# A change to a kernel

A Trainium2 kernel in Tile. Each change is traced through the code before it is run; then its result is given, and at the end why.

## The inputs

From the reference program:

~~~python
D_MODEL = 1024
BATCH = 1
SEQ = 1024
DEPTH = 2
PLE_DIM = 256
SB_HEADS = 8
SB_HEAD_DIM = 64
SB_WIDTH = SB_HEADS * SB_HEAD_DIM
RW_HEADS = 8
RW_HEAD_DIM = 64
RW_WIDTH = RW_HEADS * RW_HEAD_DIM
RW_DECAY_LORA = 64
RW_AAA_LORA = 64
RW_GATE_LORA = 160
RW_GN_EPS = 64e-5
RW_IN = 3 * RW_WIDTH + RW_DECAY_LORA + RW_AAA_LORA + RW_GATE_LORA
HYB_IN = 3 * SB_WIDTH + RW_IN
HYB_OUT = SB_WIDTH + RW_WIDTH
MLA_HEADS = 16
MLA_NOPE = 64
MLA_ROPE = 32
MLA_V = 64
MLA_Q_RANK = 384
MLA_KV_RANK = 256
MLA_DOWN = MLA_Q_RANK + MLA_KV_RANK + MLA_ROPE
ROPE_THETA = 10000.0
FFN_DIM = 2816
CONV_WIDTH = 3
Q_BLOCK = 128
NORM_EPS = 1e-6
N_EVEN = (DEPTH + 1) // 2
N_ODD = DEPTH // 2
kernel_name = "hybrid_sb_rwkv7_mla_convglu"
F32 = jnp.float32
~~~

The reference program's inputs, by name, type and shape:

~~~text
x: float32 [1, 1024, 1024]
p: float32 [2, 1, 1024, 256]
positions: int32 [1, 1024]
attn_norm: float32 [2, 1024]
ffn_norm: float32 [2, 1024]
ffn_w_in: float32 [2, 1024, 5632]
ffn_conv_w: float32 [2, 3, 2816]
ffn_conv_b: float32 [2, 2816]
ffn_w_out: float32 [2, 2816, 1024]
ple_w_proj: float32 [2, 256, 1024]
ple_norm: float32 [2, 1024]
ple_gate_norm: float32 [2, 1024]
ple_w_gate: float32 [2, 1024, 1024]
hyb_w_in: float32 [1, 1024, 3360]
hyb_w_out: float32 [1, 1024, 1024]
rw_mu: float32 [1, 1824]
rw_w0: float32 [1, 512]
rw_w2: float32 [1, 64, 512]
rw_a0: float32 [1, 512]
rw_a2: float32 [1, 64, 512]
rw_g2: float32 [1, 160, 512]
rw_k_k: float32 [1, 512]
rw_k_a: float32 [1, 512]
rw_r_k: float32 [1, 8, 64]
rw_ln_w: float32 [1, 512]
rw_ln_b: float32 [1, 512]
mla_w_down: float32 [1, 1024, 672]
mla_q_norm: float32 [1, 384]
mla_kv_norm: float32 [1, 256]
mla_w_uq: float32 [1, 384, 1536]
mla_w_ukv: float32 [1, 256, 2048]
mla_w_o: float32 [1, 1024, 1024]
final_norm: float32 [1024]
~~~

## The kernel

This version passes the check below. Parts that the changes do not touch are left out, as marked.

~~~python
from contextlib import ExitStack
import numpy as np
import concourse.bacc as bacc
import concourse.bass as bass
import concourse.tile as tile
from concourse import mybir
from concourse.bass_utils import run_bass_kernel_spmd
from concourse.masks import make_identity
F32 = mybir.dt.float32
R = mybir.dt.float32r
I32 = mybir.dt.int32
BF = mybir.dt.bfloat16
AF = mybir.ActivationFunctionType
OP = mybir.AluOpType
AX = mybir.AxisListType
PSUM = bass.MemoryType.PSUM
P = 128
S = 1024
D = 1024
KD = D // P
BW = 512
NBLK = S // BW
FFN = 2816
NFT = FFN // P
NORM_EPS = 1e-6
GN_EPS = 64e-5
HEADS = 8
# ... lines 28 to 34 stand in the diff
MLA_H = 16
QR = 384
KVR = 256
ROPE_HALF = 16
MLA_SCALE = 1.0 / float(np.sqrt(96.0))
COLS = {}
def _col_layout():
    at = 0
    for name, n in (
        ("attn_norm0", 8), ("attn_norm1", 8), ("ffn_norm0", 8), ("ffn_norm1", 8),
        ("ple_norm0", 8), ("ple_norm1", 8), ("ple_gate_norm0", 8), ("ple_gate_norm1", 8),
        ("final_norm", 8),
# ... lines 47 to 57 left out
class Trunk:
    def __init__(self, ctx, tc, t):
        self.ctx, self.tc, self.nc, self.t = ctx, tc, tc.nc, t
    def constants(self):
        nc, tc = self.nc, self.tc
        cp = self.ctx.enter_context(tc.tile_pool(reuse_waits="tile", name="const", bufs=1))
# ... lines 64 to 74 left out
        self.causal, self.before = [cp.tile([P, P], BF, name=n) for n in ("causal", "before")]
# ... lines 76 to 81 left out
    def sumsq_step(self, pool, acc, src, first):
        nc = self.nc
        if first:
            nc.scalar.activation(out=acc, in_=src, func=AF.Square)
        else:
            sq = pool.tile([P, BW], F32, name="sq", bufs=2)
            nc.scalar.activation(out=sq, in_=src, func=AF.Square)
            nc.vector.tensor_tensor(out=acc, in0=acc, in1=sq, op=OP.add)
    def rms_from(self, pool, psum, acc, n, out):
        nc = self.nc
        ps = psum.tile([P, BW], F32, name="mm")
        nc.tensor.matmul(ps, lhsT=self.ones, rhs=acc, start=True, stop=True)
# ... lines 94 to 96 left out
    def root(self, pool, psum, acc, n, tag="sd", bufs=2):
        nc, g = self.nc, BW // P
        ps = psum.tile([P, BW], F32, name="mm")
        for i in range(g):
            nc.tensor.matmul(ps[:, i:i + 1], lhsT=acc[:, i * P:(i + 1) * P], rhs=self.ones[:, 0:1], start=True, stop=True)
# ... lines 102 to 108 left out
    def spread(self, psum, diag):
        r = psum.tile([P, BW], F32, name="mm")
        self.nc.tensor.matmul(r, lhsT=self.ones, rhs=diag, start=True, stop=True)
        return r
    def split(self, hi, lo, src, eng=None):
        nc = self.nc
        nc.scalar.copy(out=hi, in_=src)
        (eng or nc.gpsimd).tensor_tensor(out=lo, in0=src, in1=hi, op=OP.subtract)
    def split_scaled(self, hi, lo, src, g):
        nc = self.nc
        nc.scalar.activation(out=hi, in_=src, func=AF.Copy, scale=g)
        nc.vector.scalar_tensor_tensor(out=lo, in0=src, scalar=g, in1=hi, op0=OP.mult, op1=OP.subtract)
    def weights(self, wp, src, kt, m, tag="", rawbufs=None, bufs=None):
        nc = self.nc
        raw = wp.tile([P, kt, m], F32, name="wraw" + tag, bufs=rawbufs or self.wbufs[0])
        nc.sync.dma_start(out=raw, in_=src)
        bufs = bufs or self.wbufs[1]
        hi = wp.tile([P, kt, m], R, name="whi" + tag, bufs=bufs)
        lo = wp.tile([P, kt, m], R, name="wlo" + tag, bufs=bufs)
        self.split(hi, lo, raw)
        return hi, lo
    def mm3(self, ps, terms, first=True, last=True, part=None):
        nc = self.nc
        seq = []
        for (wh, wl), (xh, xl) in terms:
            seq += [[(wh, xh), (wh, xl), (wl, xh)], [(wh, xh), (wl, xh)], [(wh, xl)]][0 if part is None else 1 + part]
        for i, (w, x) in enumerate(seq):
            nc.tensor.matmul(ps, lhsT=w, rhs=x, start=first and i == 0, stop=last and i == len(seq) - 1)
    def fetch(self, wp, job, bufs=None):
        src, kt, m, evac = job
        kp = min(kt, 4)
        return [(k, kp, self.weights(wp, src[:, k:k + kp], kp, m, rawbufs=bufs, bufs=bufs)) for k in range(0, kt, kp)]
    def linears(self, wp, pm, xs, jobs, major=False, before=None, between=None, ws=None, lo_last=False):
        ws = ws or [self.fetch(wp, job) for job in jobs]
        blocks = [[b] for b in range(NBLK)] if major or len(jobs) > 1 else [range(NBLK)]
        for bl in blocks:
            psums = [{} for job in jobs]
            parts = (0, 1) if lo_last and bl[0] < lo_last else (None,)
            for part in parts:
                for n, ((src, kt, m, evac), pieces) in enumerate(zip(jobs, ws)):
# ... lines 149 to 151 left out
                    for b in bl:
                        if part != 1:
                            ps[b] = pm.tile([P, BW], F32, name="mm")
                    for i, (k0, kp, (wh, wl)) in enumerate(pieces):
                        for b in bl:
                            xh, xl = xs[b]
                            self.mm3(ps[b][:m], [((wh[:, k], wl[:, k]), (xh[:, k0 + k], xl[:, k0 + k])) for k in range(kp)],
                                     first=i == 0 and part != 1, last=i == len(pieces) - 1 and part != 0, part=part)
            for b in bl:
                if before:
                    before(b)
                for (src, kt, m, evac), ps in zip(jobs, psums):
                    evac(b, ps[b])
    def operand(self, pool):
        return [(pool.tile([P, KD, BW], R, name="xh", bufs=NBLK), pool.tile([P, KD, BW], R, name="xl", bufs=NBLK))
                for b in range(NBLK)]
    def norm_split(self, pool, psum, h, xs, gname, row):
        accs, rb = [], []
        for b, (xh, xl) in enumerate(xs):
            bs = slice(b * BW, (b + 1) * BW)
            for k in range(KD):
                self.split_scaled(xh[:, k], xl[:, k], h[:, k, bs], self.col(gname, k))
        for b in range(NBLK):
            bs = slice(b * BW, (b + 1) * BW)
            acc = row.tile([P, BW], F32, name="row")
            for k in range(KD):
                self.sumsq_step(pool, acc, h[:, k, bs], k == 0)
            accs.append(acc)
        def rms(b):
            rb.append(row.tile([P, BW], F32, name="row"))
            self.rms_from(pool, psum, accs[b], D, rb[b])
        return rb, rms
# ... lines 184 to 194 stand in the diff
        nc, t = self.nc, self.t
        def job(f):
            def ev(b, ps):
                bs = slice(b * BW, (b + 1) * BW)
                nc.vector.tensor_tensor(out=h[:, f, bs], in0=h[:, f, bs], in1=ps, op=OP.add)
            return t[name][f], KD, P, ev
        jobs = [job(f) for f in range(KD)]
        ws = [self.fetch(self.wp, j) for j in jobs[:3]]
        xs = self.operand(self.xp)
        for b, (xh, xl) in enumerate(xs):
            for k in range(KD):
                self.split(xh[:, k], xl[:, k], o[k][b], eng=nc.vector)
        load_h(h)
        self.in_groups(xs, jobs, ws=ws, lo_last=True)
    def in_groups(self, xs, jobs, head=3, tail=3, before=None, last=(None, None), ws=None, lo_last=False):
        n = len(jobs)
        cuts = [0, head] + list(range(head + 1, n - tail + 1)) + [n]
        for a, b in zip(cuts, cuts[1:]):
            if a < b:
                at_end = last if b == n else (None, None)
                self.linears(self.wp, self.pm, xs, jobs[a:b], before=at_end[0] if a else before, between=at_end[1],
                             ws=None if a else ws, lo_last=lo_last and a == 0)
    def conv_glu(self, h, layer):
        nc, t = self.nc, self.t
        wp, sp, pm = self.wp, self.sp, self.pm
        w_in, w_out = t["ffn_w_in"], t["ffn_w_out"]
        xs = self.operand(self.xp)
        rb, rms = self.norm_split(sp, pm, h, xs, f"ffn_norm{layer}", self.row)
        group = 2
        def gate_up(i):
            gt = sp.tile([P, 2 + S], F32, name="gt")
            nc.vector.memset(gt[:, 0:2], 0.0)
            mh = [self.block_tile(0, R) for b in range(NBLK)]
            ml = [self.block_tile(1, R) for b in range(NBLK)]
            def gate(b, ps):
                nc.vector.tensor_tensor(out=gt[:, 2 + b * BW:2 + (b + 1) * BW], in0=ps, in1=rb[b], op=OP.mult)
            def up(b, ps):
# ... lines 232 to 235 left out
                nc.scalar.activation(out=c0, in_=gt[:, o + 2:o + 2 + BW], func=AF.Identity,
                                     scale=self.col(f"conv_w{layer}2", i), bias=self.col(f"conv_b{layer}", i))
                nc.vector.scalar_tensor_tensor(out=c0, in0=gt[:, o + 1:o + 1 + BW], scalar=self.col(f"conv_w{layer}1", i),
                                               in1=c0, op0=OP.mult, op1=OP.add)
                nc.vector.scalar_tensor_tensor(out=c0, in0=gt[:, o:o + BW], scalar=self.col(f"conv_w{layer}0", i),
# ... lines 241 to 243 left out
                self.split(mh[b], ml[b], u)
            return (w_in[layer, NFT + i], KD, P, gate), (w_in[layer, i], KD, P, up), (mh, ml)
        for c in range(NFT // group):
            todo, ms = [], []
            for i in range(c * group, (c + 1) * group):
                g, u, m = gate_up(i)
                todo += [g, u]
                ms.append(m)
            if c == 0:
                self.linears(wp, pm, xs, todo[:3], before=rms)
                todo = todo[3:]
            for job in todo:
                self.linears(wp, pm, xs, [job])
            ws = []
            for i in range(c * group, (c + 1) * group):
                src = w_out[layer, i * P:(i + 1) * P, :].rearrange("p (f m) -> p f m", m=P)
                ws.append([self.weights(wp, src[:, f:f + 4], 4, P) for f in (0, 4)])
            for b in range(NBLK):
                bs = slice(b * BW, (b + 1) * BW)
                for f in range(KD):
                    ps = pm.tile([P, BW], F32, name="mm")
# ... lines 265 to 294 stand in the diff
        sp, pm = self.sp, self.pm
        e = [[self.block_tile(b) for b in range(NBLK)] for f in range(KD)]
        eacc = [self.row.tile([P, BW], F32, name="row") for b in range(NBLK)]
        for b in range(NBLK):
            bs = slice(b * BW, (b + 1) * BW)
            nc.sync.dma_start(out=eacc[b], in_=self.ed[layer][:, KD, bs])
            for f in range(KD):
                nc.sync.dma_start(out=e[f][b], in_=self.ed[layer][:, f, bs])
        xs = self.operand(self.xp)
        rb, rms = self.norm_split(sp, pm, h, xs, f"ple_gate_norm{layer}", self.row)
        eb = []
        def before(b):
            rms(b)
            eb.append(self.row.tile([P, BW], F32, name="row"))
            self.rms_from(sp, pm, eacc[b], D, eb[b])
        def job(f):
            def ev(b, ps):
# ... lines 312 to 315 left out
                nc.vector.scalar_tensor_tensor(out=e[f][b], in0=e[f][b], scalar=self.col(f"ple_norm{layer}", f),
# ... lines 317 to 319 left out
            return t["ple_w_gate"][layer, f], KD, P, ev
        self.in_groups(xs, [job(f) for f in range(KD)], before=before, last=last)
    def ple_old(self, h, layer, last=(None, None)):
        nc, t = self.nc, self.t
        wp, sp, pm = self.wp, self.sp, self.pm
        ph = [sp.tile([P, S], R, name="ph", tag="gt") for k in range(2)]
        pl = [[sp.tile([P, BW], R, name="pl", tag=("u", "c0")[k]) for b in range(NBLK)] for k in range(2)]
        for b in range(NBLK):
            bs = slice(b * BW, (b + 1) * BW)
            for k in range(2):
                praw = wp.tile([P, BW], F32, name="praw", tag="wraw", bufs=self.wbufs[0])
                nc.sync.dma_start(out=praw, in_=t["p"][layer, :, k, bs])
                self.split(ph[k][:, bs], pl[k][b], praw)
        e = [[self.block_tile(b) for b in range(NBLK)] for f in range(KD)]
        eacc = [self.row.tile([P, BW], F32, name="row") for b in range(NBLK)]
        for f in range(KD):
            wh, wl = self.weights(wp, t["ple_w_proj"][layer, f], 2, P)
            for b in range(NBLK):
                bs = slice(b * BW, (b + 1) * BW)
                ps = pm.tile([P, BW], F32, name="mm")
                self.mm3(ps, [((wh[:, k], wl[:, k]), (ph[k][:, bs], pl[k][b])) for k in range(2)])
                nc.scalar.copy(out=e[f][b], in_=ps)
                self.sumsq_step(sp, eacc[b], e[f][b], f == 0)
        xs = self.operand(self.xp)
        rb, rms = self.norm_split(sp, pm, h, xs, f"ple_gate_norm{layer}", self.row)
        eb = []
        def before(b):
            rms(b)
            eb.append(self.row.tile([P, BW], F32, name="row"))
            self.rms_from(sp, pm, eacc[b], D, eb[b])
        def job(f):
            def ev(b, ps):
# ... lines 352 to 355 left out
                nc.vector.scalar_tensor_tensor(out=e[f][b], in0=e[f][b], scalar=self.col(f"ple_norm{layer}", f),
# ... lines 357 to 359 left out
            return t["ple_w_gate"][layer, f], KD, P, ev
        self.in_groups(xs, [job(f) for f in range(KD)], before=before, last=last)
    def final(self, out):
        nc, sp, pm = self.nc, self.sp, self.pm
        acc, scaled, diag = {}, {}, {}
        def sums(h, b):
            bs = slice(b * BW, (b + 1) * BW)
            acc[b], scaled[b] = sp.tile([P, BW], F32, name="facc", tag="c0"), []
            for k in range(KD):
                self.sumsq_step(sp, acc[b], h[:, k, bs], k == 0)
                scaled[b].append(self.block_tile(b))
                nc.scalar.activation(out=scaled[b][k], in_=h[:, k, bs], func=AF.Copy, scale=self.col("final_norm", k))
        def root(b):
            diag[b] = self.root(sp, pm, acc[b], D)
        def scale(b, pool=()):
            r = self.spread(pm, diag[b])
            if pool:
                rs = self.wp.tile([P, BW], F32, name="rs", tag="wraw", bufs=self.wbufs[0])
# ... lines 378 to 385 left out
    def rope_tables(self, sp, cosb, sinb, ssgn):
# ... lines 387 to 390 left out
        for bits in (7, 9, 11):
            step = 2.0 ** (np.floor(np.log2(left)) - bits)
            c = np.floor(left / step) * step
            parts.append(float(c))
            left -= c
        parts.append(float(np.float32(left)))
        half_pi = sp.tile([P, 1], F32, name="half_pi", bufs=1)
        nc.vector.memset(half_pi, float(np.pi / 2))
        for b in range(NBLK):
# ... lines 400 to 416 left out
    def mla_front(self, ctx, h, close_h):
        nc, tc, t = self.nc, self.tc, self.t
        wp, sp, pm, row = self.wp, self.sp, self.pm, self.row
        cosb, sinb = [sp.tile([P, S], F32, name=n, tag="gt") for n in ("cosb", "sinb")]
        ssgn = [self.block_tile(b) for b in range(NBLK)]
        self.rope_tables(sp, cosb, sinb, ssgn)
        xs = self.operand(self.xp)
        rb, rms = self.norm_split(sp, pm, h, xs, "attn_norm1", row)
        close_h()
        cp = ctx.enter_context(tc.tile_pool(reuse_waits="tile", name="mla_c", bufs=1, side="right"))
        qn = [cp.tile([P, 3, S], R, name=f"qn{i}") for i in range(2)]
        kvn = [cp.tile([P, 2, S], R, name=f"kvn{i}") for i in range(2)]
        krope = [self.block_tile(b, R) for b in range(NBLK)]
        def down(c, accs, f, src):
# ... lines 431 to 433 left out
            return t["mla_w_down"][src], KD, P, ev
        lat = []
        for nt in (3, 2):
            lat.append(([[self.block_tile(b) for b in range(NBLK)] for f in range(nt)],
                        [row.tile([P, BW], F32, name="row") for b in range(NBLK)]))
        def rotated(b, ps):
            bs = slice(b * BW, (b + 1) * BW)
            kr = self.block_tile(b)
# ... lines 442 to 447 left out
            self.split(krope[b][64:96], krope[b][96:128], t1[64:96], eng=nc.vector)
        def latent_norm(i, b, r):
            c, dst, gname = lat[i][0], (qn, kvn)[i], ("q_norm", "kv_norm")[i]
            bs = slice(b * BW, (b + 1) * BW)
            for f in range(len(c)):
                nc.vector.scalar_tensor_tensor(out=c[f][b], in0=c[f][b], scalar=self.col(gname, f),
                                               in1=r, op0=OP.mult, op1=OP.mult)
                self.split(dst[0][:, f, bs], dst[1][:, f, bs], c[f][b], eng=nc.vector if i else None)
        (cq, aq), (ckv, akv) = lat
        qrope = tc.dram_tile([2, MLA_H, 2 * ROPE_HALF, S], F32, name="qrope")
        products, rotate = self.mla_rope(qn, cosb, sinb, qrope)
        self.linears(wp, pm, xs, [down(cq, aq, f, f) for f in range(3)], before=rms)
        self.linears(wp, pm, xs, [(t["mla_w_down"][5], KD, P, rotated)])
        for b in range(NBLK):
            r = row.tile([P, BW], F32, name="row")
            self.rms_from(sp, pm, aq[b], QR, r)
            latent_norm(0, b, r)
        self.linears(wp, pm, xs, [down(ckv, akv, 0, 3)])
# ... lines 466 to 471 stand in the diff
        last = products(1, 1)
# ... lines 473 to 479 stand in the diff
        def products(b, g):
            bs = slice(b * BW, (b + 1) * BW)
            pr = []
            for j in range(2):
                wh, wl = self.weights(wp, t["mla_w_uq"][8 + 2 * g + j], 3, P)
                pr.append(pm.tile([P, BW], F32, name="mm"))
                self.mm3(pr[j], [((wh[:, k], wl[:, k]), (qn[0][:, k, bs], qn[1][:, k, bs])) for k in range(3)])
            return pr
        def rotate(b, g, pr):
            bs = slice(b * BW, (b + 1) * BW)
            a = [sp.tile([P, BW], F32, name=f"ra{j}", tag=("u", "c0")[j % 2]) for j in range(4)]
            nc.vector.tensor_tensor(out=a[0], in0=pr[0], in1=cosb[:, bs], op=OP.mult)
            nc.vector.tensor_tensor(out=a[1], in0=pr[0], in1=sinb[:, bs], op=OP.mult)
            nc.vector.tensor_tensor(out=a[2], in0=pr[1], in1=sinb[:, bs], op=OP.mult)
            nc.vector.tensor_tensor(out=a[3], in0=pr[1], in1=cosb[:, bs], op=OP.mult)
            nc.vector.tensor_tensor(out=a[0], in0=a[0], in1=a[2], op=OP.subtract)
            nc.vector.tensor_tensor(out=a[1], in0=a[1], in1=a[3], op=OP.add)
            for j in range(2):
                xh = self.block_tile(0, R)
                xl = self.block_tile(1, R)
                self.split(xh, xl, a[j])
# ... lines 501 to 511 stand in the diff
            pm = ctx.enter_context(tc.tile_pool(reuse_waits="tile", name="at_p", bufs=NP, space=PSUM))
            ps_ = ctx.enter_context(tc.tile_pool(reuse_waits="tile", name="at_ps", bufs=6 - NP, space=PSUM))
            po = ctx.enter_context(tc.tile_pool(reuse_waits="tile", name="at_po", bufs=2, space=PSUM))
            mask = cp.tile([P, BW], F32, name="mask")
            nc.vector.memset(mask, 0.0)
            nc.gpsimd.affine_select(out=mask[:, BW - P:], in_=mask[:, BW - P:], pattern=[[-1, P]], base=0,
                                    channel_multiplier=1, compare_op=OP.is_ge, fill=-1e30)
# ... lines 519 to 528 stand in the diff
                    for tt in range(KD):
                        ts = slice(tt * P, (tt + 1) * P)
                        ps = pm.tile([P, BW], F32, name="mm")
                        self.mm3(ps[:, :256], [((kvn[0][:, k, ts], kvn[1][:, k, ts]), (wh[:, k], wl[:, k])) for k in range(2)])
                        nc.scalar.copy(out=v[:, tt], in_=ps[:, :256])
                    vg[p // 2] = v
                qh = [qp.tile([P, S], R, name="qh") for e in range(2)]
                ql = [qp.tile([P, S], R, name="ql") for e in range(2)]
                ki = [2 * (p % 2) + e for e in range(2)]
                for e in range(2):
                    for i, dst in enumerate((qh, ql)):
                        nc.sync.dma_start(out=dst[e][64:96].bitcast(F32), in_=qrope[i, 2 * p + e])
                for ((wh, wl), kt, src, dh, dl) in ((ws[1], 2, kvn, [kh[i] for i in ki], [kl[i] for i in ki]),
                                                    (ws[2], 3, qn, qh, ql)):
                    for b in range(NBLK):
                        bs = slice(b * BW, (b + 1) * BW)
                        ps = pm.tile([P, BW], F32, name="mm")
                        self.mm3(ps, [((wh[:, k], wl[:, k]), (src[0][:, k, bs], src[1][:, k, bs])) for k in range(kt)])
# ... lines 547 to 550 left out
                for e in range(2):
                    mx = sp.tile([P, 8, 2], F32, name="mx")
                    nm = sp.tile([P, 8], F32, name="nm")
                    for i in range(8):
                        for c in range(i // 4 + 1):
                            n = BW if c < i // 4 else (i % 4 + 1) * P
                            ps = pm.tile([P, BW], F32, name="mm") if p else ps_.tile([P, BW], F32, name="s")
                            nc.tensor.matmul(ps[:, :n], lhsT=qh[e][0:96, i * P:(i + 1) * P], rhs=kh[ki[e]][0:96, c * BW:c * BW + n],
                                             start=True, stop=True)
                            if c < i // 4:
                                nc.vector.tensor_reduce(out=mx[:, i, 1:2], in_=ps[:, :n], axis=AX.X, op=OP.max)
                            else:
# ... lines 563 to 568 stand in the diff
                    nc.tensor.transpose(out=pt[:8, :P], in_=nm, identity=self.ident)
                    nmr = sp.tile([P, P], R, name="nmr")
                    nc.scalar.activation(out=nmr[:8], in_=pt[:8, :P], func=AF.Copy, scale=-1.0)
                    nc.sync.dma_start(out=qh[e][96:97, :].bitcast(F32).rearrange("o (i c) -> o i c", c=P), in_=nmr[:8].bitcast(F32))
                q[p] = (qh, ql, ki)
            def attend(p):
                qh, ql, ki = q[p]
                v = vg[p // 2]
                for b in range(NBLK):
                    nj = 4 * (b + 1)
                    op_ = po.tile([P, BW], F32, name="o")
                    acc = [sp.tile([P, BW], F32, name=f"acc{e}") for e in range(2)]
                    w0, late = [None, None], []
                    def product(j, off, n, ws):
                        for e in range(2):
                            vc = ((2 * p + e) % 4) * 64
                            nc.tensor.matmul(op_[64 * e:64 * e + 64, off:], lhsT=v[:, j, vc:vc + 64], rhs=ws[e][:, :n],
                                             start=j == 0, stop=j == nj - 1)
                    for j in range(nj):
# ... lines 588 to 591 left out
                        ws = []
                        for e in range(2):
# ... lines 594 to 604 left out
                            elif j == 1:
                                if off:
                                    nc.gpsimd.tensor_copy(out=acc[e][:, :off], in_=w0[e][:, :off])
                                eng.tensor_tensor(out=acc[e][:, off:], in0=w0[e][:, off:], in1=w[:, :n], op=OP.add)
                            else:
                                eng.tensor_tensor(out=acc[e][:, off:], in0=acc[e][:, off:], in1=w[:, :n], op=OP.add)
                            ws.append(w)
                        late.append((j, off, n, ws))
                        if len(late) > LATE:
                            product(*late.pop(0))
                    while late:
                        product(*late.pop(0))
                    den = pm.tile([P, BW], F32, name="mm")
                    for e in range(2):
                        nc.tensor.matmul(den[64 * e:64 * e + 64], lhsT=self.ones[:, :64], rhs=acc[e], start=True, stop=True)
                    rec = sp.tile([P, BW], F32, name="rec")
# ... lines 621 to 643 stand in the diff
        nc, tc, t = self.nc, self.tc, self.t
        self.hc = c = {}
        c["omu"] = cp.tile([P, 19], F32, name="omu")
        at = COLS["mu_r"][0]
        nc.vector.tensor_scalar(out=c["omu"][:, :15], in0=self.cols[:, at:at + 15], scalar1=-1.0, scalar2=1.0, op0=OP.mult, op1=OP.add)
        at = COLS["k_a"][0]
        nc.vector.tensor_scalar(out=c["omu"][:, 15:], in0=self.cols[:, at:at + 4], scalar1=-1.0, scalar2=1.0, op0=OP.mult, op1=OP.add)
        c["block"] = cp.tile([P, P], F32, name="block")
        nc.vector.memset(c["block"], 0.0)
        nc.vector.memset(c["block"][0:64, 0:64], 1.0)
        nc.vector.memset(c["block"][64:128, 64:128], 1.0)
        c["centre"] = cp.tile([P, P], F32, name="centre")
# ... lines 656 to 667 left out
        self.hd = {n: tc.dram_tile(s, F32, name=n) for n, s in (
            ("rv", tok), ("qq", tok), ("bk", tok), ("rho", tok[:1] + tok[2:]), ("xt", tok[:1] + tok[2:]), ("vr", tok[:1] + tok[2:]),
            ("at", tok[:1] + tok[2:]), ("sq", tok), ("sk", tok), ("sv", tok[:1] + tok[2:]),
            ("gate", tok[:1] + tok[2:]), ("bv", tok[:1] + tok[2:]))}
    def hybrid(self, h, load_h, close_h, open_blocks):
        with ExitStack() as ctx:
            self.hybrid_in(ctx.enter_context(self.tc.tile_pool(reuse_waits="tile", name="hconst", bufs=1)), h, load_h, close_h)
            open_blocks()
            o = [[self.block_tile(b) for b in range(NBLK)] for k in range(KD)]
            self.hybrid_mix(o)
        return o
    def hybrid_in(self, cp, h, load_h, close_h):
        nc, tc, t = self.nc, self.tc, self.t
        with ExitStack() as ctx, ExitStack() as c_start:
            xp = ctx.enter_context(tc.tile_pool(reuse_waits="tile", name="hy_x", bufs=1))
            wp = ctx.enter_context(tc.tile_pool(reuse_waits="tile", name="hy_w", bufs=2))
            sp = ctx.enter_context(tc.tile_pool(reuse_waits="tile", name="hy_s", bufs=1))
            pm = ctx.enter_context(tc.tile_pool(reuse_waits="tile", name="hy_p", bufs=4, space=PSUM))
            pk = ctx.enter_context(tc.tile_pool(reuse_waits="tile", name="hy_pk", bufs=1, space=PSUM))
            pa = ctx.enter_context(tc.tile_pool(reuse_waits="tile", name="hy_pa", bufs=2, space=PSUM))
            row = ctx.enter_context(tc.tile_pool(reuse_waits="tile", name="hy_row", bufs=4))
            self.wbufs = 2, 3, 1
            xs = self.operand(xp)
            lora = xp.tile([P, S], F32, name="lora")
            start = c_start.enter_context(tc.tile_pool(reuse_waits="tile", name="hy_0", bufs=2, side="right"))
            early = [(t["hyb_w_in"][n], KD, P, None) for n in (0, 2 + 3 * PAIRS, 3 + 3 * PAIRS)]
            ws = []
            for b in range(NBLK):
                ws += [self.fetch(start, job, 6) for job in (early[1:] if b else early[:1])]
                load_h(h, b)
            rb, rms = self.norm_split(sp, pm, h, xs, "attn_norm0", row)
            self.hybrid_constants(cp)
            hc, hd = self.hc, self.hd
            hc["keep"] = xp.tile([P, BW // CH, CH], F32, name="keep")
            nc.vector.memset(hc["keep"], 1.0)
            nc.vector.memset(hc["keep"][:, :, 0:1], 0.0)
            hc["wa"] = xp.tile([P, 512], F32, name="wa")
            nc.sync.dma_start(out=hc["wa"], in_=t["rw_wa"])
            def mixed(src, m, mu, omu, done):
                pf = sp.tile([P, 1 + S], F32, name="pf", bufs=1)
                nc.vector.memset(pf[:m, 0:1], 0.0)
                def ev(b, ps):
                    o = b * BW
                    nc.vector.tensor_tensor(out=pf[:m, 1 + o:1 + o + BW], in0=ps[:m], in1=rb[b][:m], op=OP.mult)
                    part = sp.tile([P, BW], F32, name="part", tag="sq", bufs=2)
# ... lines 713 to 716 left out
                return src, KD, m, ev
            def stick(p, j, pool):
                name = ("sq", "sk", "sv")[j]
                def ev(b, ps):
                    bs = slice(b * BW, (b + 1) * BW)
                    st = pool.tile([P, BW], F32, name="st", bufs=2)
                    nc.vector.scalar_tensor_tensor(out=st, in0=ps, scalar=0.125 if name == "sq" else 1.0, in1=rb[b],
# ... lines 724 to 731 left out
                    else:
                        hl = [pool.tile([P, BW], R, name="st" + x) for x in "hl"]
                        self.split(hl[0], hl[1], st)
                        for i in range(2):
                            nc.sync.dma_start(out=hd[name][p, i, :, bs], in_=hl[i].bitcast(F32))
                return t["hyb_w_in"][2 + 3 * PAIRS + 3 * p + j], KD, P, ev
            self.linears(start, pm, xs, [
                mixed(t["hyb_w_in"][0], P, self.col("mu_l"), hc["omu"][:, 12:13], lambda b: lora[:, b * BW:(b + 1) * BW]),
                stick(0, 0, start), stick(0, 1, start)], before=rms, ws=ws)
            nc.scalar.activation(out=lora[0:64], in_=lora[0:64], func=AF.Tanh)
            c_start.close()
            close_h()
            tp = ctx.enter_context(tc.tile_pool(reuse_waits="tile", name="hy_t", bufs=1, side="right"))
            side = []
            def one(job):
                self.linears(wp, pm, xs, [job])
                if side and next(side[0], side) is side:
                    side.pop(0)
            tiles, rates, prep = {}, {}, {}
            def proj(p, j):
                name, off = ("r", "k", "v")[j], 4 * j
                got = tiles[p, name] = []
                def done(b):
                    got.append(tp.tile([P, BW], F32, name="x" + name, bufs=2 if name == "v" else 4))
                    return got[-1]
                one(mixed(t["hyb_w_in"][1 + 3 * p + j], P, self.col("mu_" + name, p), hc["omu"][:, off + p:off + p + 1], done))
            def begin(p, b):
                prep[p, b] = self.rwkv_prepare(tp, pk, pa, p, b, *rates[p][b], *[tiles[p, n][b] for n in "vrk"])
                next(prep[p, b])
            def end(p, b):
                next(prep[p, b], None)
            gates = [[], []]
            def gate_proj(j):
                m = (P, 32)[j]
                def done(b):
                    gates[j].append(tp.tile([P, BW], F32, name="xg", tag="xr", bufs=4))
# ... lines 768 to 770 left out
            def gate_out():
                raw, gh, gl, raw1 = [tp.tile([P, 512], F32 if n[0] == "r" else R, name="g2" + n, tag="xk", bufs=4)
                                     for n in ("raw", "hi", "lo", "raw1")]
                nc.sync.dma_start(out=raw, in_=t["rw_g2"][0:P])
                self.split(gh, gl, raw)
                for i in range(3):
                    nc.sync.dma_start(out=raw1[32 * i:32 * i + 32], in_=t["rw_g2"][P:])
                gs = tp.tile([P, 512], R, name="g2s", tag="xv", bufs=2)
                nc.scalar.copy(out=gs[:96], in_=raw1[:96])
                nc.vector.tensor_tensor(out=gs[32:64], in0=raw1[32:64], in1=gs[32:64], op=OP.subtract)
                for b in range(NBLK):
# ... lines 782 to 784 left out
                    xh, xl = [tp.tile([P, BW], R, name="sg" + n, tag="sg", bufs=2) for n in "hl"]
                    xs1 = tp.tile([P, BW], R, name="sgs", tag="a", bufs=2)
                    self.split(xh, xl, x)
# ... lines 788 to 798 left out
                    yield
            def inverses(g):
                xd = yield from self.rwkv_invert(tp, g)
                yield from self.rwkv_merge(tp, pa, g, xd)
            more = [lambda p=p, j=j: one(stick(p, j, tp)) for p in range(PAIRS) for j in range(3)][2:]
            more[6:6] = [lambda j=j: gate_proj(j) for j in range(2)]
            for p, q in ((0, 1), (2, 3)):
# ... lines 806 to 823 left out
                side.append(inverses(p // 2))
# ... lines 825 to 830 left out
            for job in more:
                next(gate)
                job()
            for _ in gate:
                pass
            while side:
                for _ in side.pop(0):
                    pass
    def rwkv_rates(self, tp, pa, lora, p):
# ... lines 840 to 843 left out
        for b in range(NBLK):
            bs = slice(b * BW, (b + 1) * BW)
            for i, (name, dst, bias) in enumerate((("sg", logs, "w0"), ("a", rate, "a0"))):
                dst.append(tp.tile([P, BW], F32, name=name, bufs=2))
# ... lines 848 to 851 left out
        for b in range(NBLK):
# ... lines 853 to 861 left out
            got.append((ep, em, rate[b], gs))
        return got
    def rwkv_prepare(self, tp, pk, pa, p, b, ep, em, a, sg, v, r, k):
        nc, hc, hd = self.nc, self.hc, self.hd
        bs = slice(b * BW, (b + 1) * BW)
# ... lines 867 to 882 left out
        sq = temp("sq")
        nc.scalar.activation(out=sq, in_=k, func=AF.Square, scale=kk)
        ps = pa.tile([P, BW], F32, name="aux")
        nc.tensor.matmul(ps, lhsT=hc["block"], rhs=sq, start=True, stop=True)
        nc.vector.tensor_scalar(out=sq, in0=ps, scalar1=1e-24, scalar2=None, op0=OP.max)
        nc.vector.reciprocal(out=sq, in_=sq)
        nc.vector.scalar_tensor_tensor(out=sq, in0=k, scalar=kk, in1=sq, op0=OP.mult, op1=OP.mult)
        nc.vector.tensor_tensor(out=ch(ar[:, 0]), in0=ch(sq), in1=ep[:, :, 0:CH], op=OP.mult)
# ... lines 891 to 903 left out
        yield
        ps = pa.tile([P, BW], F32, name="aux")
        nc.tensor.matmul(ps, lhsT=hc["rk"][:, p], rhs=kn, start=True, stop=True)
        bv = tp.tile([P, BW], F32, name="bv", tag="sq")
# ... lines 908 to 938 left out
    def rwkv_invert(self, tp, g):
# ... lines 940 to 952 left out
        for s in range(H - 1):
# ... lines 954 to 959 left out
            if s % 8 == 7:
                yield
# ... lines 962 to 967 left out
    def rwkv_merge(self, tp, pa, g, xd):
        nc, hd = self.nc, self.hd
        H = CH // 2
        for p in range(2):
# ... lines 972 to 996 left out
            yield
    def hybrid_mix(self, o):
        tc = self.tc
        with ExitStack() as ctx:
            rp = ctx.enter_context(tc.tile_pool(reuse_waits="tile", name="rw_p", bufs=1))
            pc = ctx.enter_context(tc.tile_pool(reuse_waits="tile", name="rw_ps", bufs=1, space=PSUM))
            pz = ctx.enter_context(tc.tile_pool(reuse_waits="tile", name="mix_z", bufs=2, space=PSUM))
            pw = ctx.enter_context(tc.tile_pool(reuse_waits="tile", name="mix_w", bufs=2, space=PSUM))
# ... lines 1005 to 1009 left out
            total = sum(i + 1 for _, i, _ in units)
            steps, due = 0, []
            def advance(n, done):
                nonlocal steps
                if steps == 3 * NCH or steps * total * LEAD >= done * 3 * NCH:
                    return
                next(chain)
# ... lines 1017 to 1019 left out
                if steps % (3 * NCH // NBLK) == 0:
                    last = finish(steps * NBLK // (3 * NCH) - 1)
                    next(last)
                    due.append((n + WAIT, last))
            for u in units[:AHEAD]:
                first(*u)
            done = 0
            for n, unit in enumerate(units):
                done += unit[1] + 1
                if n + AHEAD < len(units):
                    first(*units[n + AHEAD])
# ... lines 1031 to 1033 left out
                if n >= DELAY:
                    third(*units[n - DELAY])
                advance(n, done)
                if due and n >= due[0][0]:
                    next(due.pop(0)[1], None)
            for unit in units[len(units) - DELAY:]:
# ... lines 1040 to 1042 left out
            for _, last in due:
                next(last, None)
    def rwkv_chain(self, ctx, pp, y):
        nc, tc, hc, hd = self.nc, self.tc, self.hc, self.hd
        W = 2
        wp = ctx.enter_context(tc.tile_pool(reuse_waits="tile", name="rc_w", bufs=2))
        sp = ctx.enter_context(tc.tile_pool(reuse_waits="tile", name="rc_s", bufs=2))
        zp = ctx.enter_context(tc.tile_pool(reuse_waits="tile", name="rc_z", bufs=1))
# ... lines 1051 to 1062 left out
        def window(c):
            ts = slice(c * CH, (c + W) * CH)
            i = (c // W) % 2
            rv, qq, bk = [wp.tile([P, 2, PAIRS, W, CH], F32, name=n) for n in ("rv", "qq", "bk")]
# ... lines 1067 to 1079 left out
        for c in range(NCH):
# ... lines 1081 to 1091 left out
            yield
# ... lines 1093 to 1097 left out
            yield
# ... lines 1099 to 1108 left out
            py = pp.tile([P, PAIRS, 64], F32, name="py", bufs=1)
# ... lines 1110 to 1117 left out
            yield
    def rwkv_out(self, ctx, pw, y, o):
        nc, tc, t, hc, hd = self.nc, self.tc, self.t, self.hc, self.hd
        sp = ctx.enter_context(tc.tile_pool(reuse_waits="tile", name="ro_s", bufs=1))
# ... lines 1122 to 1124 left out
        def squares(c):
            sq = sp.tile([P, 2, PAIRS, 64], F32, name="gsq")
            nc.scalar.activation(out=sq, in_=y[:, c:c + 2], func=AF.Square)
            nc.vector.tensor_reduce(out=var[:, c:c + 2], in_=sq, axis=AX.X, op=OP.add)
        def finish(b):
            bs = slice(b * BW, (b + 1) * BW)
            groups = [slice(c, c + G) for c in range(b * n, (b + 1) * n, G)]
            def load(p):
                got = []
                for name in ("bv", "gate"):
                    got.append(sp.tile([P, BW], F32, name=name, bufs=2))
# ... lines 1136 to 1143 left out
            yield
            for p in range(PAIRS):
# ... lines 1146 to 1158 left out
                if p + 2 < PAIRS:
                    ahead.append(load(p + 2))
        return squares, finish
    def stick_breaking(self, ctx, pz, pw, o):
        nc, tc, hd = self.nc, self.tc, self.hd
        sp = ctx.enter_context(tc.tile_pool(reuse_waits="tile", name="sb_s", bufs=2))
        po = ctx.enter_context(tc.tile_pool(reuse_waits="tile", name="sb_o", bufs=2, space=PSUM))
        zero = sp.tile([P, 1], F32, name="zero", bufs=1)
        nc.gpsimd.memset(zero, 0.0)
        def load(p):
            v = sp.tile([P, KD, P], F32, name="v")
            nc.sync.dma_start(out=v, in_=hd["sv"][p].rearrange("s (c x) -> s c x", x=P))
            kl = sp.tile([P, S], R, name="kl")
            nc.sync.dma_start(out=kl.bitcast(F32), in_=hd["sk"][p, 1])
            sets = []
            for e, halves in enumerate(((slice(0, 64), slice(64, 128)), (slice(64, 128), slice(0, 64)))):
                rows = slice(64 * e, 64 * e + 64)
                q, kh = [sp.tile([P, S], R, name=n, bufs=3) for n in ("q", "kh")]
                for i, half in enumerate(halves):
                    nc.sync.dma_start(out=q[half].bitcast(F32), in_=hd["sq"][p, i, rows])
                    nc.sync.dma_start(out=kh[half].bitcast(F32), in_=hd["sk"][p, 0, rows])
                sets.append((q, kh, q[rows], kl[rows]))
            return v, sets
        pairs = [load(0)]
        weights, outs = {}, {}
        def first(p, i, e):
            if (i, e) == (ORDER[2], 0) and p + 1 < PAIRS:
                pairs.append(load(p + 1))
# ... lines 1187 to 1204 left out
            weights[p, i, e] = take
        def second(p, i, e):
            take = weights.pop((p, i, e))
            w = sp.tile([P, KD, P], F32, name=f"wt{e}")
# ... lines 1209 to 1215 left out
        def third(p, i, e):
            if e:
                v = pairs[p][0]
                ws = [outs.pop((p, i, h)) for h in range(2)]
                out = po.tile([P, P], F32, name="o")
                for j in range(i + 1):
                    for h in range(2):
                        nc.tensor.matmul(out[64 * h:64 * h + 64], lhsT=v[:, j, 64 * h:64 * h + 64], rhs=ws[h][:, j],
# ... lines 1224 to 1226 left out
    def pool_tile(self, ctx, name, side):
        pool = ctx.enter_context(self.tc.tile_pool(reuse_waits="tile", name=name, bufs=1, side=side))
        return pool.tile([P, KD, S], F32, name=name)
    def open_blocks(self):
        self.mp = self.ctx.enter_context(self.tc.tile_pool(reuse_waits="tile", name="blocks", bufs=8, side="right"))
    def run(self):
        nc, t = self.nc, self.t
        self.constants()
        self.ed = [self.tc.dram_tile([P, KD + 1, S], F32, name=f"embed{layer}") for layer in range(2)]
        def load(src):
            def into(h, blocks=range(NBLK)):
                for b in blocks:
                    bs = slice(b * BW, (b + 1) * BW)
                    for k in range(KD):
                        nc.sync.dma_start(out=h[:, k, bs], in_=src[:, k, bs])
            return into
        with ExitStack() as c_x:
            x = self.pool_tile(c_x, "x", "right")
            o = self.hybrid(x, lambda h, b: load(t["x"])(h, [b]), c_x.close, self.open_blocks)
        with ExitStack() as c_mla:
            with ExitStack() as c_h, ExitStack() as c_tail:
                h = self.pool_tile(c_h, "h", "right")
# ... lines 1249 to 1252 left out
                hd = self.tc.dram_tile([P, KD, S], F32, name="hd")
                for b in range(NBLK):
                    bs = slice(b * BW, (b + 1) * BW)
                    for k in range(KD):
                        nc.sync.dma_start(out=hd[:, k, bs], in_=h[:, k, bs])
                front = self.mla_front(c_mla, h, c_h.close)
            o = self.mla_attention(*front)
        wp = self.ctx.enter_context(self.tc.tile_pool(reuse_waits="tile", name="w1", bufs=2, side="right"))
        h = self.pool_tile(self.ctx, "h1", "right")
        self.open_tail(self.ctx, wp)
# ... lines 1263 to 1277 left out
INPUTS = ("x", "p", "positions", "cols", "ffn_w_in", "ffn_w_out", "ple_w_proj", "ple_w_gate", "hyb_w_in", "hyb_w_gl", "hyb_w_out",
          "rw_wa", "rw_g2", "mla_w_down", "mla_w_uq", "mla_w_uk", "mla_w_uv", "mla_w_o")
# ... lines 1280 to 1284 left out
def layout(inputs):
    g = {k: np.asarray(v) for k, v in inputs.items()}
    a = {}
    a["x"] = np.ascontiguousarray(g["x"][0].T.reshape(KD, P, S).transpose(1, 0, 2))
# ... lines 1289 to 1291 left out
    a["ple_w_proj"] = np.stack([_blocks(w) for w in g["ple_w_proj"]])
# ... lines 1293 to 1312 left out
    tiles.append(rw[:, 1664:1792])
# ... lines 1314 to 1338 left out
    uq = g["mla_w_uq"][0].reshape(QR, MLA_H, 96)
    rope = uq[:, :, 64:].reshape(QR, 2, 8, 2, ROPE_HALF).transpose(0, 1, 3, 2, 4).reshape(QR, -1)
    a["mla_w_uq"] = _blocks(np.concatenate([uq[:, :, :64].reshape(QR, -1), rope], axis=1))
    ukv = g["mla_w_ukv"][0].reshape(KVR, MLA_H, P)
    a["mla_w_uk"] = _blocks(ukv[:, :, :64].reshape(KVR, -1))
    a["mla_w_uv"] = _blocks(ukv[:, :, 64:].reshape(KVR, -1), 256)
# ... lines 1345 to 1348 left out
def kernel(**inputs):
# ... lines 1350 to 1352 left out
    t["out"] = nc.dram_tensor("out_0", (P, KD, S), F32, kind="ExternalOutput").ap()
    with tile.TileContext(nc) as tc, ExitStack() as ctx:
# ... lines 1355 to 1358 left out
~~~

## The check

Each version is built for the chip and then run in the instruction-level simulator with its race detector on. The run must end, and the outputs must be finite and agree with the reference within bounds. A version can fail by a data race, a semaphore race, a deadlock, NaN or inf, wrong values, a read of memory that it has not written, or a refusal by the build. The simulator fills memory that was never written with NaN and refuses most reads of bytes that still belong to an earlier tile. Tile gives a tile its slot at its first write; tiles of one tag take their slots in the order in which the code first writes them, while other ready work may be reordered; a deadlock over slots is found when the kernel is built.

## Change 1, to the kernel above

~~~diff
--- before.py
+++ after.py
@@ -28,7 +28,9 @@
 PAIRS = HEADS // 2
 CH = 64
 NCH = S // CH
-LEAD, AHEAD, WAIT, DELAY, LATE, NP = 1.0, 3, 7, 1, 1, 3
+BES = (3, 5, 6, 7)
+FRONT = 8
+LEAD, AHEAD, WAIT, DELAY, LATE, NP, EMB = 1.0, 3, 7, 1, 1, 3, 2
 ORDER = (0, 7, 1, 6, 2, 5, 3, 4)
 SB_COST = PAIRS * KD * (KD + 1) // 2
 DECAY_C = float(np.exp(-0.5))
@@ -184,11 +186,13 @@
     def open_tail(self, ctx, wp=None):
         tc = self.tc
         self.wbufs = 3, 6, 2
-        self.xp = ctx.enter_context(tc.tile_pool(reuse_waits="tile", name="x", bufs=NBLK))
         self.wp = wp or ctx.enter_context(tc.tile_pool(reuse_waits="tile", name="w", bufs=2))
         self.sp = ctx.enter_context(tc.tile_pool(reuse_waits="tile", name="s", bufs=2))
         self.row = ctx.enter_context(tc.tile_pool(reuse_waits="tile", name="row", bufs=6))
         self.pm = ctx.enter_context(tc.tile_pool(reuse_waits="tile", name="mm", bufs=8, space=PSUM))
+        c_x = ctx.enter_context(ExitStack())
+        self.xp = c_x.enter_context(tc.tile_pool(reuse_waits="tile", name="x", bufs=NBLK))
+        self.close_x = c_x.close
     def block_tile(self, i, dtype=F32):
         return self.mp.tile([P, BW], dtype, name="mh" if i % 2 == 0 else "ml", bufs=8)
     def out_proj(self, name, o, load_h, h):
@@ -265,30 +269,32 @@
                     self.mm3(ps, [((w[f // 4][0][:, f % 4], w[f // 4][1][:, f % 4]), (mh[b], ml[b]))
                                   for w, (mh, ml) in zip(ws, ms)])
                     nc.vector.tensor_tensor(out=h[:, f, bs], in0=h[:, f, bs], in1=ps, op=OP.add)
-    def embed(self, layer, wp, tile, psum):
+    def embed(self, layer, wp, psum):
         nc, t = self.nc, self.t
         out = self.ed[layer]
+        es = [self.block_tile(i) for i in range(2)]
+        xs = [(self.block_tile(0, R), self.block_tile(1, R)) for k in range(2)]
+        acc, sq = [self.block_tile(i) for i in range(2)]
         for b in range(NBLK):
             bs = slice(b * BW, (b + 1) * BW)
-            xs = []
             for k in range(2):
-                raw = tile("raw", F32)
-                nc.sync.dma_start(out=raw, in_=t["p"][layer, :, k, bs])
-                xs.append((tile("hi", R), tile("lo", R)))
-                self.split(*xs[k], raw)
-            acc = tile("acc", F32)
+                nc.sync.dma_start(out=es[k], in_=t["p"][layer, :, k, bs])
+                self.split(*xs[k], es[k])
+            weights = lambda f: self.weights(wp, t["ple_w_proj"][layer, f], 2, P, tag="e", rawbufs=2, bufs=2)
+            ws = [weights(f) for f in range(EMB)]
             for f in range(KD):
-                wh, wl = self.weights(wp, t["ple_w_proj"][layer, f], 2, P, tag="e", rawbufs=2, bufs=2)
+                yield
+                wh, wl = ws[f]
                 ps = psum()
                 self.mm3(ps, [((wh[:, k], wl[:, k]), xs[k]) for k in range(2)])
-                e = tile("e", F32)
+                if f + EMB < KD:
+                    ws.append(weights(f + EMB))
+                e = es[f % 2]
                 nc.scalar.copy(out=e, in_=ps)
                 nc.sync.dma_start(out=out[:, f, bs], in_=e)
-                sq = tile("sq", F32) if f else acc
-                nc.gpsimd.tensor_tensor(out=sq, in0=e, in1=e, op=OP.mult)
+                nc.scalar.activation(out=sq if f else acc, in_=e, func=AF.Square)
                 if f:
                     nc.gpsimd.tensor_tensor(out=acc, in0=acc, in1=sq, op=OP.add)
-                yield
             nc.sync.dma_start(out=out[:, KD, bs], in_=acc)
     def ple(self, h, layer, last=(None, None)):
         nc, t = self.nc, self.t
@@ -466,6 +472,10 @@
         for g in range(2):
             rotate(0, g, products(0, g))
         self.linears(wp, pm, xs, [down(ckv, akv, 1, 4)])
+        self.close_x()
+        ap = ctx.enter_context(tc.tile_pool(reuse_waits="tile", name="at_w", bufs=2, side="right"))
+        embed = self.embed(1, ap, lambda: self.psum_embed())
+        self.psum_embed = lambda: pm.tile([P, BW], F32, name="mm")
         roots = [self.root(sp, pm, akv[0], KVR)]
         rotate(1, 0, products(1, 0))
         roots.append(self.root(sp, pm, akv[1], KVR))
@@ -473,7 +483,10 @@
         for b in range(NBLK):
             latent_norm(1, b, self.spread(pm, roots[b]))
         rotate(1, 1, last)
-        return qn, kvn, krope, qrope
+        ws = self.mla_fetch(ap, 0)
+        for n in range(FRONT):
+            next(embed)
+        return qn, kvn, krope, qrope, ap, ws, embed
     def mla_rope(self, qn, cosb, sinb, qrope):
         nc, t = self.nc, self.t
         wp, sp, pm = self.wp, self.sp, self.pm
@@ -501,11 +514,14 @@
                 for i, x in enumerate((xh, xl)):
                     nc.sync.dma_start(out=qrope[i, 8 * g:8 * g + 8, 16 * j:16 * j + 16, bs], in_=x.bitcast(F32))
         return products, rotate
-    def mla_attention(self, qn, kvn, krope, qrope):
+    def mla_fetch(self, wp, p):
+        t = self.t
+        wv = self.weights(wp, t["mla_w_uv"][p // 2], 2, 256, tag="v", rawbufs=1, bufs=1) if p % 2 == 0 else None
+        return [wv] + [self.weights(wp, t[n][p], kt, P, tag="q", rawbufs=2, bufs=2) for n, kt in (("mla_w_uk", 2), ("mla_w_uq", 3))]
+    def mla_attention(self, qn, kvn, krope, qrope, wp, ws, embed):
         nc, tc, t = self.nc, self.tc, self.t
         with ExitStack() as ctx:
             cp = ctx.enter_context(tc.tile_pool(reuse_waits="tile", name="at_c", bufs=1))
-            wp = ctx.enter_context(tc.tile_pool(reuse_waits="tile", name="at_w", bufs=2))
             sp = ctx.enter_context(tc.tile_pool(reuse_waits="tile", name="at_s", bufs=2))
             qp = ctx.enter_context(tc.tile_pool(reuse_waits="tile", name="at_q", bufs=4))
             vp = ctx.enter_context(tc.tile_pool(reuse_waits="tile", name="at_v", bufs=2))
@@ -519,10 +535,7 @@
             kh = [cp.tile([P, S], R, name=f"kh{i}") for i in range(4)]
             kl = [cp.tile([P, S], R, name=f"kl{i}") for i in range(4)]
             vg, q = {}, {}
-            def fetch(p):
-                wv = self.weights(wp, t["mla_w_uv"][p // 2], 2, 256, tag="v", rawbufs=1, bufs=1) if p % 2 == 0 else None
-                return [wv] + [self.weights(wp, t[n][p], kt, P, tag="q", rawbufs=2, bufs=2) for n, kt in (("mla_w_uk", 2), ("mla_w_uq", 3))]
-            def prep(p, ws):
+            def prep(p, ws, beside=None):
                 if p % 2 == 0:
                     v = vp.tile([P, KD, 4 * 64], F32, name="v")
                     wh, wl = ws[0]
@@ -563,6 +576,8 @@
                                 junk = sp.tile([P, BW], mybir.dt.bfloat16, name="junk", bufs=1)
                                 nc.vector.tensor_tensor_reduce(out=junk[:, :n], in0=ps[:, :n], in1=mask[:, BW - n:], scale=1.0,
                                                                scalar=-3e38, op0=OP.add, op1=OP.max, accum_out=mx[:, i, 0:1])
+                        if beside and i in BES:
+                            beside()
                     nc.vector.tensor_copy(out=nm[:, 0:4], in_=mx[:, 0:4, 0])
                     nc.vector.tensor_tensor(out=nm[:, 4:8], in0=mx[:, 4:8, 0], in1=mx[:, 4:8, 1], op=OP.max)
                     pt = pm.tile([P, BW], F32, name="mm")
@@ -621,23 +636,19 @@
                     nc.vector.reciprocal(out=rec, in_=den)
                     nc.vector.tensor_tensor(out=o[p][b], in0=op_, in1=rec, op=OP.mult)
             o = [[self.block_tile(b) for b in range(NBLK)] for p in range(MLA_H // 2)]
-            ws = fetch(0)
+            self.psum_embed = lambda: po.tile([P, BW], F32, name="eo", tag="o")
             for i in range(4):
                 for b, x in enumerate(krope):
                     bs = slice(b * BW, (b + 1) * BW)
                     nc.sync.dma_start(out=kh[i][64:96, bs].bitcast(F32), in_=x[64:96].bitcast(F32))
                     nc.sync.dma_start(out=kl[i][64:96, bs].bitcast(F32), in_=x[96:128].bitcast(F32))
                 nc.vector.memset(kh[i][96:97].bitcast(F32), 1.0)
-            prep(0, ws)
-            tags = {"raw": "rec", "hi": "w", "lo": "w", "e": "acc0", "sq": "acc1", "acc": "eacc"}
-            bufs = {"w": 6, "eacc": 1}
-            tile_ = lambda n, d: sp.tile([P, BW], d, name="e" + n, tag=tags[n], bufs=bufs.get(tags[n], 2))
-            for layer in (1,):
-                for _ in self.embed(layer, wp, tile_, lambda: po.tile([P, BW], F32, name="eo", tag="o", bufs=2)):
-                    pass
+            prep(0, ws, lambda: next(embed, None))
+            for _ in embed:
+                pass
             for p in range(MLA_H // 2):
                 if p + 1 < MLA_H // 2:
-                    prep(p + 1, fetch(p + 1))
+                    prep(p + 1, self.mla_fetch(wp, p + 1))
                 attend(p)
         return o
     def hybrid_constants(self, cp):
~~~

### Trace

1. The hunks in order.
   - Constants: adds `BES`, `FRONT = 8`, `EMB = 2`; the tuple has seven names and seven values.
   - `open_tail`: pool `x` opens last, in its own stack, with `self.close_x`.
   - `embed`: tiles move from attention's `sp` tags to `block_tile` (tags mh/ml, 8 slots each); weights are fetched two ahead; the square moves from GpSimd to ACT; the yield moves to the head of each `f`.
   - `mla_front`: closes `x`, opens `at_w` on the right, starts `embed`, calls `mla_fetch(ap, 0)`, steps 8 times and returns seven values.
   - `mla_fetch` replaces the local `fetch`; `mla_attention` gets `wp, ws, embed`.
   - `prep` gains `beside`. The old embed loop and its tags go; `psum_embed` is switched to `po`.

2. Is the generator stepped safely? `embed = self.embed(1, ap, lambda: self.psum_embed())` runs no body code until the first `next`, and `self.psum_embed` is set on the following line. There are 2 × 8 = 16 yields. Eight `next(embed)` calls stop at the yield for b=0, f=7, with f=0..6 traced, so there is no StopIteration. In `prep(0, ...)`, `beside` fires for i in (3,5,6,7) and e in 0,1, which is 8 calls: the ninth overall finishes f=7 of b=0, stores `acc`, loads b=1 and stops at f=0; the sixteenth stops at f=7 of b=1. `for _ in embed: pass` runs the last f and the last `acc` store. All 18 columns of `ed[1]` (8 f plus `KD`, two blocks) are written before `ple` reads them.

3. Which PSUM does each step use? In front it is `pm.tile(..., name="mm")` from the 8-bank pool. At the pause after step 8 no PSUM tile is held, since `ps` for f=6 was already read by `nc.scalar.copy`. The pool then closes with `c_tail`. `mla_attention` sets `self.psum_embed` to `po.tile(..., tag="o")` before `prep(0, ...)`, so the old pool is never asked again. Attention's banks are 3 + 3 + 2 = 8, and "eo" shares the two slots of "o". No bank is added.

4. Do the weight slots cycle? Tag "e" has two slots each of raw, hi and lo. At block start `ws` holds f=0,1. At f=0 `mm3` reads `ws[0]`, and only then is `weights(2)` traced, taking the slot of f=0. At f=3, f=5 is fetched after f=3's matmuls. At f=6 and f=7 nothing is fetched (8 is not below `KD`). For b=1, `weights(0)` and `weights(1)` take the slots of f=6,7, whose matmuls are traced already. No requested slot belongs to a tile with a reader still to come in the code.

5. Can the mh/ml slots deadlock? Embed takes `es` one mh and one ml, `xs` two and two, `acc` mh, `sq` ml: four of each. They are first written after the last `rotate(1, 1, last)`. Before that, with `b` even for mh: `ssgn`, `krope`, three of `cq`, two of `ckv`, `kr` and the rotate pairs, as in the passing code. By the time embed starts, `latent_norm(1, ...)` and the rotates are traced, so only `krope` must survive: 1 + 4 = 5 of 8.

6. `o` asks for 8 mh and 8 ml, yet embed holds four of each during `prep(0)`. Is that a cycle? The `block_tile` calls for `o` come early, but slots are given at the first write, which is `nc.vector.tensor_tensor(out=o[p][b], ...)` in `attend`. `attend(0)` follows `for _ in embed: pass`. The `krope` copies into `kh`/`kl` also precede it. Every holder is released by instructions written earlier that need nothing from `o`. All of embed's tiles, `sq` included (f=1), are first written in front, so none queues behind `o`. No cycle.

7. Are rewritten tiles ordered? `es[f % 2]` is written by ACT at f, stored by DMA, squared by ACT, and rewritten at f+2. For b=1 the input DMA overwrites `es[k]` after f=6,7's stores and squares. These are the same tile objects, so the tracked write-after-read deps cover them. `xs` for b=1 is rewritten after b=0's f=7 matmuls, which step nine traces first. `acc` for b=1 is rewritten by `Square` at f=0 after `dma_start(out=out[:, KD, bs], in_=acc)`. At f=0 only `acc` is written and nothing reads `sq`; at f≥1 `sq` is written before GpSimd reads it.

8. Operand legality. `split` writes hi on ACT and lo on GpSimd, all in SBUF. The matmul operands are R tiles written by those two. ACT reads PSUM `ps` into SBUF. GpSimd's remaining add touches only `acc` and `sq`, both in SBUF, so the PSUM page's ban on GpSimd is kept. ACT `Square` is one of the functions the Trainium skill's ScalarE page lists, and the function `sumsq_step` already uses here. Values are unchanged in meaning: the sum of e² over eight f.

9. Is `x` dead at `close_x()`? Its readers are the `linears(wp, pm, xs, ...)` calls, the last being `down(ckv, akv, 1, 4)` just above. What follows uses `qn`, `akv`, `c`, `wp`, `sp`, `row`. `rb` lives in `row`. Nothing later in the printed front reads `xs`. New tiles over that area wait on the old readers through the pool's release tracking, and those matmuls are earlier in PE's order.

10. Do pools close in stack order? On the left the tail now is w, s, row, x, so `x` is on top; `mm` is PSUM. On the right: blocks, then h closed by `close_h`, then `mla_c`, then `at_w`; both of the latter are in `c_mla` and unwind in reverse. When `c_tail` exits, the nested stack is already empty. In the final tail `c_x` is entered after `mm`, so it unwinds first.

11. Space. `x` is 2 tags × 2 slots × 16 KiB = 64 KiB. `at_w` is v 3 × 2 KiB, q 6 × 1.5 KiB, e 6 × 1 KiB = 21 KiB, opened after the 64 KiB is freed. In attention `at_w` merely moves sides, and the 2 KiB `eacc` disappears. The tag "w" keeps whatever attend's left-out lines ask for. No growth.

12. Do `at_w` tiles outlive their pool, and does the prefetched `ws` hold? `mla_fetch(ap, 0)` fills v (one slot) and both q slots; `prep(0, ws, ...)` reads them, and `mla_fetch(wp, 1)` comes after it. Tag v is next written for p=2, after `prep(0)`'s v matmuls. `ap` stays open until `c_mla` exits, after `mla_attention`. Embed's `ws[7]` sits in `ap`, and its `xs` sit in the blocks pool, which outlives both phases.

13. Names. The seven returned values match the seven parameters. The remaining `wp` is the parameter. The only printed call of `embed` is the new one; layer 0 has `ple_old`. Lines 1249 to 1252 and 1263 to 1277 are left out, so a caller there is not checked.

14. Weighing. No step leaves a fault. The riskiest new access is embed holding eight block tiles across the front/attention seam while `o` wants all sixteen; `for _ in embed: pass` ahead of the first `attend` closes it. Closing `x` early is second, settled by the last `linears` standing above it. The forecast is a pass.

Verdict before the run: it passes the check (chance of passing: 87 in 100).

### Result

The version passed the check.

## Why change 1 passed

A near version produced NaN or inf:

~~~text
NonfiniteError: embed1_85 has 65536 nan elements, 100%
~~~

From that version to this one:

~~~diff
--- before.py
+++ after.py
@@ -645,4 +645,6 @@
                 nc.vector.memset(kh[i][96:97].bitcast(F32), 1.0)
             prep(0, ws, lambda: next(embed, None))
+            for _ in embed:
+                pass
             for p in range(MLA_H // 2):
                 if p + 1 < MLA_H // 2:
~~~

The easiest place to break is the end of the `embed` generator. It has 16 yields (2 blocks × 8 `f`), each ahead of its `f`. `FRONT` steps it 8 times. `prep(0, ws, lambda: next(embed, None))` steps it 8 more: two `e`, four `i` in `BES`. The sixteenth call stops at the yield of b=1, f=7, so that column's matmul and store and the closing `nc.sync.dma_start(out=out[:, KD, bs], in_=acc)` are still unissued. Only `for _ in embed: pass` issues them.

The near version differs by just those two lines. Its message, `embed1_85 has 65536 nan elements, 100%`, fits a read of a whole [128, 512] piece (128 × 512 = 65536) of `embed1`. Two such pieces stay unwritten: column f=7 and column `KD` of b=1. `ple` reads both, `KD` first (`out=eacc[b]`), so that read is the likely one; the message does not name it. The deciding rule comes from the code, that a Python generator issues nothing past the yield it last stopped at, and from the check, that memory never written is filled with NaN.

On a chip. No chip run of this version is shown, and a pass in the simulator leaves that open.

The trace in hindsight. The forecast was right. Step 2 decided it: its count ends with "the sixteenth stops at f=7 of b=1" and gives the rest to the final loop, as the near version's run confirms.

Step 14's "`for _ in embed: pass` ahead of the first `attend` closes it", said of the slot seam, holds for this version: the body left after the sixteenth call still uses embed's block tiles, and the line issues it before `o` is written. Without that line the near version was still built and run, up to a NaN; no slot deadlock was reported. There the leftover body is never issued, and all 16 `next` calls already precede `attend(0)`. What step 14 leaves out is the line's other job, the last two pieces.

Steps 3 and 10 (what opens and closes with `c_tail`) and step 13 ("layer 0 has `ple_old`") lean on left-out lines. The pass settles the doubts over slots, pool order and space for the check.

To carry over. When a loop of work becomes a generator stepped from other code, count yields against `next` calls. With the yield at the head of the body, as many calls as yields still leave the last body and the tail unissued, so look for the loop that drains it before its output is read.
